# A change to a kernel

A Trainium2 kernel in raw Bass. Each change is traced through the code before it is run; then its result is given, and at the end why.

## The inputs

From the reference program:

~~~python
D_MODEL = 1024
BATCH = 1
SEQ = 1024
DEPTH = 2
CHUNK = 64
Q_BLOCK = 128
N_MIXERS = 2
N_DIFF_LAYERS = (DEPTH + N_MIXERS - 1) // N_MIXERS
N_MLA_LAYERS = DEPTH // N_MIXERS
DA_HEAD_DIM = 64
DA_HEADS = D_MODEL // (2 * DA_HEAD_DIM)
MLA_HEADS = 16
MLA_NOPE = 64
MLA_ROPE = 32
MLA_V = 64
MLA_Q_LORA = 512
MLA_KV_LORA = 256
ROPE_THETA = 10000.0
REL_BUCKETS = 32
REL_MAX_DIST = 128
D_FF = 4 * D_MODEL
DEEPNORM_ALPHA = (2 * DEPTH) ** 0.25
DEEPNORM_BETA = (8 * DEPTH) ** -0.25
LN_EPS = 1e-5
RMS_EPS = 1e-6
kernel_name = 'hybrid_diffattn_mla_deepnorm_adaln_encoder'
F32 = jnp.float32
~~~

The reference program's inputs, by name, type and shape:

~~~text
x: float32 [1, 1024, 1024]
c: float32 [1, 1024]
pos_offset: int32 [1]
ada_w: float32 [2, 1024, 6144]
ada_b: float32 [2, 6144]
ln_g: float32 [2, 2, 1024]
ln_b: float32 [2, 2, 1024]
rel_table: float32 [32, 8]
da_w_qkv: float32 [1, 1024, 3072]
da_w_o: float32 [1, 1024, 1024]
da_lam_q1: float32 [1, 64]
da_lam_k1: float32 [1, 64]
da_lam_q2: float32 [1, 64]
da_lam_k2: float32 [1, 64]
da_subln_w: float32 [1, 128]
mla_w_down: float32 [1, 1024, 800]
mla_q_norm_w: float32 [1, 512]
mla_w_uq: float32 [1, 512, 1536]
mla_kv_norm_w: float32 [1, 256]
mla_w_ukv: float32 [1, 256, 2048]
mla_w_o: float32 [1, 1024, 1024]
ffn_w1: float32 [2, 1024, 4096]
ffn_w2: float32 [2, 4096, 1024]
~~~

## The kernel

This version passes the check below. Parts that the changes do not touch are left out, as marked.

~~~python
import math
from contextlib import ExitStack
import concourse.bass as bass
from concourse import mybir
F32 = mybir.dt.float32
F32R = mybir.dt.float32r
I32 = mybir.dt.int32
ALU = mybir.AluOpType
ACT = mybir.ActivationFunctionType
P = 128
D = 1024
S = 1024
KT = D // P
HALF = 512
NH = S // HALF
NQ = S // P
DEPTH = 2
# ... lines 18 to 20 left out
HD = 64
# ... lines 22 to 32 left out
BW = 512
# ... lines 34 to 38 left out
FF_CHUNKS = D_FF // D
# ... lines 40 to 47 left out
LAST_DOWN = (2 * FF_CHUNKS) * KT
E_WO0 = 0
E_MLP0 = E_WO0 + NH * KT
MLP_PRODUCTS = FF_CHUNKS * 2 * NH * KT
E_LAST = MLP_PRODUCTS - NH * KT
E_DOWN = E_MLP0 + MLP_PRODUCTS
E_WO1 = E_DOWN + NH * DOWN_TILES
E_MLP1 = E_WO1 + NH * KT
# ... lines 56 to 86 left out
def encoder(nc, x, c, pos_offset, ada_w, ada_b, ln_g, ln_b, rel_table, w_qkv, w_o0, lq1, lk1, lq2,
# ... lines 88 to 90 left out
    with ctx:
# ... lines 92 to 95 left out
        def sem(name):
            return ctx.enter_context(nc.semaphore(name))
        with nc.sbuf_tensor("x_rows", [P, KT, S], F32) as xin, nc.sbuf_tensor("bias_row", [P, KT * S], F32) as brow:
            pass
        U = sb("U", [P, 2, KT, S], F32R)
        X = sb("X", [P, KT, S])
        with nc.sbuf_tensor("ada_first", [P, KT, 2 * S], F32) as ada0:
# ... lines 103 to 106 left out
        ada = sb("ada", [P, 2, 2, BW])
        acc = sb("acc", [P, BW])
        tmp = sb("tmp", [P, 4, HALF])
# ... lines 110 to 113 left out
        adab = sb("adab", [P, DEPTH * 48])
# ... lines 115 to 133 left out
        def prob(s): return X[:, 2 * (s % 2), :], X[:, 2 * (s % 2) + 1, :]
        bias = [X[:, 4, :], X[:, 5, :]]
        vT = X[:, 6, :]
        osq, oraw, orstd, ofin = (X[:, 7, i * PAIR:(i + 1) * PAIR] for i in range(4))
        bvec = brow[0:HEADS0, 0:bias_d.shape[1]]
        acc0 = ada[:, :, :, :].rearrange("p a b n -> p (a b n)")
        vT1 = X[:, 5, :]
        sinT, cosT = (ada[:, k, :, :].rearrange("p a n -> p (a n)") for k in range(2))
        obot, osum = X[:, 4, 0:PAIR], X[:, 4, PAIR:2 * PAIR]
        def rope_a(n): return tmp[:, 2 * n, :]
        def rope_b(n): return tmp[:, 2 * n + 1, :]
        prob1 = [X[:, 0, :], X[:, 1, :]]
# ... lines 146 to 148 left out
        def rn_sq(hf): return X[:, 6, hf * HALF:(hf + 1) * HALF]
        def rn_bank(k, hf): return ((MUB, VARB), (TB[:, :], VB[:, :]))[k][hf]
        KR = slice(NOPE, NOPE + ROPE)
        MR = slice(NOPE + ROPE, NOPE + ROPE + NQ)
        PA = [ps("PA0", HALF), ps("PA1", HALF)]
        SC = [ps("SC0", S), ps("SC1", S)]
        TB = ps("TB", HALF)
        VB = ps("VB", HALF)
        def t1_bank(p, ix): return (TB, PA[1])[(13 * p + ix) % 2]
        dense_bank = [PA[0][:, :], PA[1][:, :], SC[0][:, 0:HALF], SC[0][:, HALF:S]]
        def ln_tmp(m, hf):
            if m == 3 or (m != 1 and hf == 1):
# ... lines 161 to 166 stand in the diff
        def half(hf): return slice(hf * HALF, (hf + 1) * HALF)
        consts_in = sem("consts_in"); vecs_in = sem("vecs_in"); x_in = [sem("x_in0"), sem("x_in1")]; rel_in = sem("rel_in")
        w_in = [sem("w_in0"), sem("w_in1")]; w_hi = sem("w_hi"); w_lo = sem("w_lo");
        swap_in = [sem("swap_in0"), sem("swap_in1")]
        ada_in = [sem("ada_in0"), sem("ada_in1")]; ada_macs = sem("ada_macs")
        modp = sem("modp"); mod_done = sem("mod_done")
        d_ready = sem("d_ready"); d_evac = sem("d_evac"); relu_done = sem("relu_done"); h_hi = sem("h_hi")
        h_ready = sem("h_ready")
        ones_set = sem("ones_set"); vec_t = sem("vec_t"); vec_done = sem("vec_done")
        dve_seq = sem("dve_seq"); act_seq = sem("act_seq"); pool_seq = sem("pool_seq")
        lam_e = sem("lam_e"); lam_d = sem("lam_d"); lam_p = sem("lam_p"); lam_set = sem("lam_set")
        sig_e = sem("sig_e");
        bvec_set = sem("bvec_set"); bvec_out = sem("bvec_out"); bias_spread = sem("bias_spread")
        bias_in = [sem("bias_in0"), sem("bias_in1")]; bias_masked = sem("bias_masked")
        xt = sem("xt"); ada0_in = [sem(f"ada0_in{u}") for u in range(KT // 2)]; aff_set = sem("aff_set"); x_hi = sem("x_hi"); x_z = sem("x_z"); x_lo = sem("x_lo")
        z_out = sem("z_out"); z_in = [sem("z_in0"), sem("z_in1")]; zs_out = [sem("zs_out0"), sem("zs_out1")]
        ln_s = sem("ln_s"); ln_mu = sem("ln_mu"); ln_d = sem("ln_d"); ln_q = [sem("ln_q0"), sem("ln_q1")]; ln_a = [sem("ln_a0"), sem("ln_a1")]
# ... lines 184 to 189 stand in the diff
        cq_ready = sem("cq_ready")
        rope_done_k = sem("rope_done_k"); k_dup = sem("k_dup"); o_in = sem("o_in"); o_last = sem("o_last")
        def head_sems(l):
            return {n: sem(f"{n}{l}") for n in (
# ... lines 194 to 197 left out
        A_G, A_B, A_AG, A_AB, A_GATE, A_SUB, A_T = range(7)
# ... lines 199 to 202 left out
        class Seq:
            def __init__(self, eng, s):
                self.eng, self.sem, self.base, self.n = eng, s, 0, 0
            def __call__(self, ins):
                ins.then_inc(self.sem, 1)
                self.n += 1
                self.eng.wait_ge(self.sem, self.base + self.n)
# ... lines 210 to 222 left out
        def _(sp):
# ... lines 224 to 232 left out
            sp.dma_start(tmp[0:96, 0, 0:P], ada_b.rearrange("l (j p) -> (l j) p", p=P)).then_inc(vecs_in, 16)
            sp.dma_start(tmp[0:8, 1, 0:P], c.rearrange("o (j p) -> (o j) p", p=P)).then_inc(vecs_in, 16)
            sp.dma_start(tmp[8:40, 1, 0:P], ln_g.rearrange("l k (j p) -> (l k j) p", p=P)).then_inc(vecs_in, 16)
            sp.dma_start(tmp[40:72, 1, 0:P], ln_b.rearrange("l k (j p) -> (l k j) p", p=P)).then_inc(vecs_in, 16)
            sp.dma_start(tmp[72:73, 1, 0:P], subln_w).then_inc(vecs_in, 16)
            sp.dma_start(tmp[73:77, 1, 0:P], q_norm_w.rearrange("o (j p) -> (o j) p", p=P)).then_inc(vecs_in, 16)
            sp.dma_start(tmp[77:79, 1, 0:P], kv_norm_w.rearrange("o (j p) -> (o j) p", p=P)).then_inc(vecs_in, 16)
            with nc.allow_non_contiguous_dma(reason="256 words"):
                sp.dma_start(lam[0:HEADS0, 4:4 + REL_BUCKETS], rel_table.rearrange("b h -> h b")).then_inc(rel_in, 16)
            for k, v in enumerate((lq1, lk1, lq2, lk2)):
                sp.dma_start(tmp[0:1, 3, k * HD:(k + 1) * HD], v).then_inc(vecs_in, 16)
# ... lines 244 to 249 left out
            sp.dma_start(posi[:, :], pos_offset.rearrange("(o n) -> o n", o=1).to_broadcast([P, 1])).then_inc(pos_in, 16)
# ... lines 251 to 254 left out
            for t in range(KT):
                sp.wait_ge(x_z, NH * (t + 1))
                sp.dma_start(z_d[t, :, :], X[:, t, :]).then_inc(z_out, 16)
# ... lines 258 to 269 left out
            def load_z(hf):
                sp.dma_start(X[:, :, half(hf)], z_d.rearrange("t p s -> p t s")[:, :, half(hf)]).then_inc(z_in[hf], 16)
# ... lines 272 to 313 left out
            def mlp_loads(l, g):
# ... lines 315 to 330 left out
                    with sp.Fori(0, KT // 2) as jp:
                        up_slabs(g + KT, 8 * ch + jp, jp, ch)
                    with sp.Fori(0, KT // 2) as jp:
                        down_slabs(g + 2 * KT, 8 * ch + jp, jp, ch)
                last = FF_CHUNKS - 1
# ... lines 336 to 341 stand in the diff
            mlp_loads(0, G_MLP0)
            wd = w_down.rearrange("(t p) n -> p t n", p=P)
            swap = ((0, ROPE // 2), (ROPE // 2, 0))
            def load_swapped(slot, kt, cols):
                view = raw[:, slot, 0:kt * P].rearrange("p (t n) -> p t n", n=P)
                for dst, src in swap:
                    sp.dma_start(view[:, :, 96 + dst:96 + dst + ROPE // 2], cols(src)).then_inc(swap_in[slot], 16)
            k0_col = Q_LORA + KV_LORA
            for hf in range(NH):
                g = G_DOWN + hf * DOWN_TILES
                for j in range(QT + KVT):
                    load_slab(g + j, 0, w_src(w_down, j, KT), KT)
                    if j == 3:
                        sp.wait_ge(ln_z, KT * (NH + hf + 1))
                        sp.dma_start(z_d.rearrange("t p s -> p t s")[:, :, half(hf)], X[:, :, half(hf)])\
# ... lines 357 to 361 left out
                load_swapped(g_kr % 2, KT, lambda src: wd[:, :, k0_col + src:k0_col + src + ROPE // 2])
            def uq_slab(g0, hi, h):
# ... lines 364 to 368 left out
                load_swapped(slot, QT, lambda src: head[:, :, bass.ds(h * 96 + NOPE + src, ROPE // 2)])
# ... lines 370 to 391 left out
            with sp.Fori(0, HEADS1 // 2 - 1) as i:
                heads1(0, i)
                heads1(1, i)
            heads1(0, HEADS1 // 2 - 1, True)
# ... lines 396 to 409 stand in the diff
            def ada_loads(l, b, nb):
                src = ada_w[l].rearrange("(t p) n -> p t n", p=P)
                for u in range(KT // 2):
                    pool.wait_ge(ada_macs, 8 * nb + 2 * u - 2)
                    pool.dma_start(ada[:, u % 2, :, :],
                                   src[:, 2 * u:2 * u + 2, bass.ds(b * BW, BW)]).then_inc(ada_in[u % 2], 16)
            def bias_load(p, h, k):
                pool.dma_start(bias[p], bias_t[bass.ds(h, 1), :, :].rearrange("a p s -> (a p) s")).then_inc(bias_in[p], 16)
                pool.wait_ge(bias_in[p], 16 * (k + 1))
                half = st[0:CHUNK, 13:14].to_broadcast([CHUNK, CHUNK])
                nc.gpsimd.tensor_tensor(bias[p][0:CHUNK, S - CHUNK:S], half, half, ALU.add)\
                    .then_inc(bias_masked, 1)
            pool.wait_ge(rel_in, 16)
            for n, (r0, r1, b) in enumerate(rel_ranges()):
                ins = nc.gpsimd.tensor_copy(bvec[:, r0 + S - 1:r1 + S - 1],
                                            lam[0:HEADS0, 4 + b:5 + b].to_broadcast([HEADS0, r1 - r0]))
# ... lines 426 to 451 left out
            def residual(m, hf):
                for t in range(KT):
                    pool.wait_ge(ln_u, KT * (NH * m + hf) + t + 1)
                    nc.gpsimd.tensor_scalar(X[:, t, half(hf)], X[:, t, half(hf)], aff[:, A_AG, t:t + 1],
                                            aff[:, A_AB, t:t + 1], ALU.mult, ALU.add).then_inc(ln_z, 1)
# ... lines 457 to 488 left out
            pool.wait_ge(d_evac, E_DOWN)
            eye = ident[MR, MR].unsqueeze(2).to_broadcast([NQ, NQ, CHUNK])
            for k in range(2):
# ... lines 492 to 497 left out
                nc.gpsimd.tensor_scalar(late, eye, MASKED, 1.0, ALU.mult, ALU.mult).then_inc(mask_rows, 1)
# ... lines 499 to 541 left out
        def _(act):
            def split_hi(g0, hi, kt, products, count):
# ... lines 544 to 547 left out
                nc.scalar.activation(W[:, slot, 0, 0:kt * P], raw[:, slot, 0:kt * P], ACT.Copy).then_inc(w_hi, 1)
# ... lines 549 to 553 left out
            nc.scalar.activation(cact[:, :], vec[:, 0:KT], ACT.Exp, scale=-1.0).then_inc(sig_e, 1)
            act.wait_ge(lam_d, 1)
            nc.scalar.activation(lam[0:1, 0:2], lam[0:1, 0:2], ACT.Exp).then_inc(lam_e, 1)
            for n in range(KT * NH):
                t, hf = n // NH, n % NH
                act.wait_ge(xt, n + 1)
                nc.scalar.activation(X[:, t, half(hf)], dense_bank[n % 4], ACT.Copy, scale=ALPHA).then_inc(x_z, 1)
# ... lines 561 to 563 left out
            for n in range(KT * NH):
                t, hf = n % KT, n // KT
                nc.scalar.activation(U[:, 0, t, half(hf)], X[:, t, half(hf)], ACT.Identity, scale=aff[:, A_G, t:t + 1],
                                     bias=modv(0, 0)[:, t:t + 1]).then_inc(x_hi, 1)
            a0 = HS[0]
            def copy_piece0(p, h, piece):
# ... lines 570 to 572 left out
                if j == 1:
                    nc.scalar.activation(vT[:, cols], PA[n0][:, :], ACT.Copy).then_inc(a0["v_evac"], 1)
                    return
                for comp in range(2):
                    src = PA[n0][comp * HD:(comp + 1) * HD, :]
# ... lines 578 to 584 left out
            def copy_t(s, ix, hi_dst, src):
                act.wait_ge(s["t_ready"], ix + 1)
                nc.scalar.activation(hi_dst, src, ACT.Copy).then_inc(s["t_hi"], 1)
# ... lines 588 to 593 left out
            def exps0(h, s):
                n = (s + 1) * P
                act.wait_ge(a0["nm_ready"], NQ * h + s + 1)
                for comp in range(2):
                    w = prob(s)[comp][:, 0:n]
                    nc.scalar.activation(w, w, ACT.Exp, bias=st[:, 4 + comp:5 + comp],
                                         accum_out=st[:, 6 + comp:7 + comp]).then_inc(a0["p_ready"], 1)
            def scale0(h, s):
                act.wait_ge(a0["a_raw"], NQ * h + s + 1)
                w = prob(s)[0][:, 0:(s + 1) * P]
                nc.scalar.activation(w, w, ACT.Copy, scale=st[:, 8:9]).then_inc(a0["a_ready"], 1)
            def a_hi(h, s, part):
                dst, nb = at_group(0, s, part, AT0)
                copy_t(a0, 14 * h + group_of0(s, part), dst, t_psum(nb))
            def rms_of_pair(h, pair):
# ... lines 609 to 612 left out
                nc.scalar.activation(orstd, orstd, ACT.Exp, scale=-0.5).then_inc(a0["r_ready"], 1)
            def out_hi(s, h, pair, rows, src):
# ... lines 615 to 617 left out
                nc.scalar.activation(ostage[0:rows, 0, :].bitcast(F32R), src, ACT.Copy).then_inc(s["o_hi"], 1)
            def out_square(h, pair):
                act.wait_ge(a0["o_ready"], 4 * h + pair + 1)
                nc.scalar.activation(osq, VB[:, 0:PAIR], ACT.Square).then_inc(a0["o_sq"], 1)
# ... lines 622 to 679 left out
            def ln_act(m, hf, step):
                n, scratch = NH * m + hf, ln_tmp(m, hf)
                def square(k):
                    act.wait_ge(ln_d, 2 * n + 1 + k // 2)
                    if k >= 2:
                        act.wait_ge(ln_a[hf], 3 * m + k - 1)
                    dst = scratch[:, 0:2, :] if k == 0 else scratch[:, 2:4, :]
                    nc.scalar.activation(dst, X[:, 2 * k:2 * k + 2, half(hf)], ACT.Square).then_inc(ln_q[hf], 1)
                if step == 1:
                    if m in (1, 3) and hf == 1:
                        act.wait_ge(ln_u if m == 1 else ln_n, KT * n if m == 1 else 4 * n)
                    square(0)
                    square(1)
                elif step == 2:
                    square(2)
                elif step == 3:
                    square(3)
                elif step == 4:
                    act.wait_ge(ln_var, n + 1)
                    nc.scalar.activation(scratch[:, 3, :], ln_banks(m, hf)[1], ACT.Ln, scale=1.0 / D, bias=eps_ln)\
                        .then_inc(ln_l, 1)
                    act.wait_ge(ln_l, n + 1)
                    nc.scalar.activation(scratch[:, 3, :], scratch[:, 3, :], ACT.Exp, scale=-0.5).then_inc(ln_r, 1)
                for t in LN_TILES.get(step, ()):
                    act.wait_ge(ln_n, 4 * n + t // 2 + 1)
                    if m == 3:
                        if KT * hf + t >= 2:
                            act.wait_ge(fin_t, KT * hf + t - 1)
                        nc.scalar.activation(tmp[:, t % 2, :], X[:, t, half(hf)], ACT.Identity,
                                             scale=aff[:, A_G, t:t + 1], bias=aff[:, A_B, t:t + 1]).then_inc(fin_y, 1)
                        continue
                    nc.scalar.activation(U[:, 0, t, half(hf)], X[:, t, half(hf)], ACT.Identity,
                                         scale=aff[:, A_G, t:t + 1], bias=aff[:, A_B, t:t + 1]).then_inc(ln_h, 1)
                    if t >= 2:
                        act.wait_ge(ln_u, KT * n + t - 1)
                    nc.scalar.activation(scratch[:, t % 2, :], X[:, t, half(hf)], ACT.Identity,
                                         scale=aff[:, A_G, t:t + 1], bias=aff[:, A_B, t:t + 1]).then_inc(ln_f, 1)
            def wo_phase(l, g, e, heads_done, count):
                for i in range(WO_SLABS):
                    if i == 0:
                        split_hi(g + 1, 0, KT, heads_done, count)
                    else:
# ... lines 722 to 727 stand in the diff
                    act.wait_ge(d_evac, n - 1)
                    nc.scalar.activation(tmp[:, b, :], bank, ACT.Relu).then_inc(relu_done, 1)
                    act.wait_ge(relu_done, m + 1)
                    nc.scalar.activation(hi, tmp[:, b, :], ACT.Square).then_inc(h_hi, 1)
# ... lines 732 to 734 left out
                def up(ch, jp):
                    for k in range(2):
                        split_hi(g + KT + k + 1, 8 * ch + jp, KT, d_ready, e + 2 * k + 32 * ch + 4 * jp)
# ... lines 738 to 742 left out
                def down(ch, jp):
                    for k in range(2):
                        split_hi(g + 2 * KT + k + 1, 8 * ch + jp, KT, d_ready, e + 16 + 2 * k + 32 * ch + 4 * jp)
                for q in range(NH * KT):
                    split_hi(g + q + 1, 0, KT, d_ready, e + q)
# ... lines 748 to 751 left out
                    if q < KT:
                        ln_act(2 * l, 1, q)
# ... lines 754 to 763 left out
                if l == 0:
                    sine_tables()
                for i in range(NH * KT):
                    if l == 0 or i < NH * KT - 1:
# ... lines 768 to 773 stand in the diff
                nc.scalar.activation(sinT[KR, :], sinT[KR, :], ACT.Sin, scale=cst[KR, P + 1:P + 2]).then_inc(rope_set, 1)
                nc.scalar.activation(cosT[KR, :], cosT[KR, :], ACT.Sin).then_inc(rope_set, 1)
                nc.scalar.preload_act_table_set("natural_log_exp_and_others")
            wo_phase(0, G_WO0, E_WO0, a0["pj_ready"], 6 * HEADS0)
            mlp(0, G_MLP0, E_MLP0)
# ... lines 779 to 781 left out
            def rms(k, hf, tiles):
                act.wait_ge(rn_s, (QT + KVT) * hf + (QT if k == 0 else QT + KVT))
                bank = rn_bank(k, hf)
                nc.scalar.activation(bank, bank, ACT.Ln, scale=1.0 / (tiles * P), bias=eps_rms).then_inc(rn_l, 1)
                act.wait_ge(rn_l, 2 * hf + k + 1)
                nc.scalar.activation(bank, bank, ACT.Exp, scale=-0.5).then_inc(rn_r, 1)
            def latents_hi(hf, t0, t1):
                act.wait_ge(d_ready, E_DOWN + DOWN_TILES * (hf + 1))
                for t in range(t0, t1):
                    act.wait_ge(rn_m, (QT + KVT) * hf + t + 1)
                    nc.scalar.activation(U[:, 0, t, half(hf)], X[:, t, half(hf)], ACT.Copy).then_inc(rn_h, 1)
            def latent_evac(hf, j):
                n = E_DOWN + DOWN_TILES * hf + j
                bank = dense_bank[n % 4]
                act.wait_ge(d_ready, n + 1)
                if j == QT + KVT:
                    act.wait_ge(ln_u, KT * NH * 2)
                    nc.scalar.activation(rope_a(hf)[KR, :], bank[KR, :], ACT.Copy)
                    nc.scalar.activation(rope_b(hf)[KR, :], bank[96:96 + ROPE, :], ACT.Copy).then_inc(d_evac, 1)
                    return
                if j == 0:
                    act.wait_ge(zs_out[hf], 16)
                    act.wait_ge(d_evac, E_DOWN)
                else:
                    act.wait_ge(rn_s, (QT + KVT) * hf + j)
                nc.scalar.activation(rn_sq(hf), bank, ACT.Square).then_inc(rn_q, 1)
                nc.scalar.activation(X[:, j, half(hf)], bank, ACT.Copy).then_inc(d_evac, 1)
# ... lines 809 to 833 left out
            def copy_piece(p, h, piece, bank):
# ... lines 835 to 837 left out
                if kv:
                    nc.scalar.activation(vT1[NOPE:P, cols], bank[NOPE:P, :], ACT.Copy).then_inc(a1["v_evac"], 1)
                dst = (k1 if kv else q1)(p, 0)
                nc.scalar.activation(dst[0:NOPE, cols], bank[0:NOPE, :], ACT.Copy, scale=1.0 if kv else SCALE1)\
                    .then_inc(a1["pj_hi"], 1)
            def exp1(h, s):
                n = (s + 1) * P
                act.wait_ge(a1["nm_ready"], NQ * h + s + 1)
                nc.scalar.activation(prob1[s % 2][:, 0:n], SC[s % 2][:, 0:n], ACT.Exp, bias=neg_max(s),
                                     accum_out=row_sum(s)).then_inc(a1["p_ready"], 1)
            def p_hi(h, p, s, part):
                ix = group_of(s, part)
                dst, nb = at_group(0, s, part, at1(s // 2))
# ... lines 851 to 853 left out
            def out_bottom(h, pair):
                act.wait_ge(a1["o_ready"], 4 * h + pair + 1)
                nc.scalar.activation(obot[0:VD, :], VB[VD:P, 0:PAIR], ACT.Copy).then_inc(a1["o_sq"], 1)
# ... lines 857 to 893 left out
                heads1(1, i)
            heads1(0, HEADS1 // 2 - 1, True)
            heads1(1, HEADS1 // 2 - 1, True)
            out_bottom(HEADS1 - 1, 3)
# ... lines 898 to 905 stand in the diff
            def split_lo(g0, hi, kt):
                slot = g0 % 2
                dve.wait_ge(w_hi, g0 + 2 * hi + 1)
                nc.vector.tensor_tensor(W[:, slot, 1, 0:kt * P], raw[:, slot, 0:kt * P],
                                        W[:, slot, 0, 0:kt * P].bitcast(F32), ALU.subtract).then_inc(w_lo, 1)
            def ada_mac(nb, t):
# ... lines 912 to 914 left out
                src, by = ada[:, slot, t % 2, :], cact[:, t:t + 1]
                if t == 0:
                    dve.wait_ge(modp, nb)
                    ins = nc.vector.tensor_scalar(acc[:, :], src, by, None, ALU.mult)
                else:
                    dve.wait_ge(ada_macs, 8 * nb + t)
                    ins = nc.vector.scalar_tensor_tensor(acc[:, :], src, by, acc[:, :], ALU.mult, ALU.add)
                ins.then_inc(ada_macs, 1)
            def mod_add(nb, cols):
                dve.wait_ge(modp, nb + 1)
                nc.vector.tensor_tensor(mod[:, cols], VB[:, HALF - 4:HALF], adab[:, cols], ALU.add).then_inc(mod_done, 1)
# ... lines 926 to 930 left out
            nc.vector.tensor_copy(adab[:, :], TB[:, 0:96])
            nc.vector.tensor_copy(vec[:, :], TB[:, 96:175]).then_inc(vec_done, 1)
            dve.wait_ge(vecs_in, 16 * 11)
            for k in range(2):
                q = tmp[0:1, 3, 2 * k * HD:(2 * k + 1) * HD]
                kk = tmp[0:1, 3, (2 * k + 1) * HD:(2 * k + 2) * HD]
                ins = nc.vector.tensor_tensor_reduce(out=acc[0:1, k * HD:(k + 1) * HD], in0=q, in1=kk, scale=1.0,
                                                     scalar=0.0, op0=ALU.mult, op1=ALU.add, accum_out=lam[0:1, k:k + 1])
# ... lines 939 to 963 left out
            nc.vector.tensor_tensor(mod[:, 0:16], VB[:, HALF - 16:HALF], adab[:, 0:16], ALU.add).then_inc(mod_done, 4)
            dve.wait_ge(mod_done, 4)
            own(nc.vector.tensor_scalar(aff[:, A_T, :], modv(0, 1), 1.0, None, ALU.add))
            nc.vector.tensor_scalar(aff[:, A_G, :], aff[:, A_T, :], 1.0 / ALPHA, None, ALU.mult).then_inc(aff_set, 1)
# ... lines 968 to 984 left out
            def lo_t(s, ix, dst, src, hi_ap):
                dve.wait_ge(s["t_hi"], ix + 1)
                nc.vector.tensor_tensor(dst, src, hi_ap.bitcast(F32), ALU.subtract).then_inc(s["t_evac"], 1)
# ... lines 988 to 992 left out
            def a_lo(h, s, part):
                dst, nb = at_group(1, s, part, AT0)
                lo_t(a0, 14 * h + group_of0(s, part), dst, TB[:, 0:nb * P].rearrange("p (b q) -> p b q", q=P),
                     at_group(0, s, part, AT0)[0])
            def max0(h, p, s):
                n = (s + 1) * P
                for comp in range(2):
                    dve.wait_ge(a0["s_ready"], 2 * (NQ * h + s) + comp + 1)
                    nc.vector.memset(st[:, 16 + comp:17 + comp], 0.0)
                    nc.vector.tensor_tensor_reduce(out=prob(s)[comp][:, 0:n], in0=SC[comp][:, 0:n],
                                                   in1=bias[p][:, S - n:S], scale=1.0, scalar=-3e38, op0=ALU.add,
                                                   op1=ALU.max, accum_out=st[:, comp:comp + 1]).then_inc(a0["s_max"], 1)
                dve.wait_ge(a0["s_max"], 2 * (NQ * h + s + 1))
                nc.vector.tensor_scalar(st[:, 4:6], st[:, 0:2], -1.0, None, ALU.mult).then_inc(a0["nm_ready"], 1)
            def lo_piece0(p, h, piece):
# ... lines 1008 to 1010 left out
                for comp in range(2):
                    own_rows, other = slice(comp * HD, (comp + 1) * HD), slice((1 - comp) * HD, (2 - comp) * HD)
                    src = PA[n0][own_rows, :]
# ... lines 1014 to 1031 left out
            def heads0(h0, i, last=False):
# ... lines 1033 to 1037 left out
                for s in range(NQ):
# ... lines 1039 to 1051 left out
                    nc.vector.scalar_tensor_tensor(prob(s)[0][:, 0:n], prob(s)[1][:, 0:n], st[:, 10:11],
                                                   prob(s)[0][:, 0:n], ALU.mult, ALU.add).then_inc(a0["a_raw"], 1)
# ... lines 1054 to 1126 left out
            def gated_add(n, bank, j, hf):
                dve.wait_ge(d_ready, n + 1)
# ... lines 1129 to 1133 left out
                nc.vector.scalar_tensor_tensor(tile, bank, by, tile, ALU.mult, ALU.add).then_inc(d_evac, 1)
            def ln_add(n, j, hf):
                if j == 0:
                    return
                dve.wait_ge(d_evac, n + 1)
                first = X[:, 0, half(hf)] if j == 1 else ln_sum[hf]
                ins = nc.vector.tensor_tensor(ln_sum[hf], first, X[:, j, half(hf)], ALU.add)
                if j < KT - 1:
                    own(ins)
                else:
                    ins.then_inc(ln_s, 1)
            def ln_dve(m, hf, step):
                n, scratch = NH * m + hf, ln_tmp(m, hf)
                def center(k):
                    tiles = X[:, 4 * k:4 * k + 4, half(hf)]
                    nc.vector.tensor_tensor(tiles, tiles, ln_sum[hf].unsqueeze(1).to_broadcast([P, 4, HALF]),
                                            ALU.subtract).then_inc(ln_d, 1)
                def add_squares(k):
                    dve.wait_ge(ln_q[hf], 4 * m + k + 1)
                    if k > 1:
                        dve.wait_ge(ln_a[hf], 3 * m + k - 1)
                    nc.vector.tensor_tensor(scratch[:, 0:2, :], scratch[:, 0:2, :], scratch[:, 2:4, :], ALU.add)\
                        .then_inc(ln_a[hf], 1)
                if step == 0:
                    if hf == 0:
                        affine(m)
                    dve.wait_ge(ln_mu, n + 1)
                    nc.vector.tensor_scalar(ln_sum[hf], ln_banks(m, hf)[0], 1.0 / D, None, ALU.mult).then_inc(ln_m, 1)
                    dve.wait_ge(ln_m, n + 1)
                    center(0)
                elif step == 1:
                    center(1)
                elif step == 2:
                    add_squares(1)
                    add_squares(2)
                elif step == 3:
                    add_squares(3)
                elif step == 4:
                    dve.wait_ge(ln_r, n + 1)
                    for k in range(4):
                        tiles = X[:, 2 * k:2 * k + 2, half(hf)]
                        nc.vector.tensor_tensor(tiles, tiles, scratch[:, 3, :].unsqueeze(1).to_broadcast([P, 2, HALF]),
                                                ALU.mult).then_inc(ln_n, 1)
                for t in LN_TILES.get(step, ()):
                    if m == 3:
                        f = KT * hf + t
                        dve.wait_ge(fin_t, f + 1)
                        if f >= 2:
                            dve.wait_ge(fin_out[f % 2], 16 * (f // 2))
                        nc.vector.tensor_copy(tmp[:, 2 + t % 2, :], ln_banks(m, hf)[t % 2]).then_inc(fin_e, 1)
                        continue
                    dve.wait_ge(ln_h, KT * n + t + 1)
                    dve.wait_ge(ln_f, KT * n + t + 1)
                    nc.vector.tensor_tensor(U[:, 1, t, half(hf)], scratch[:, t % 2, :], U[:, 0, t, half(hf)].bitcast(F32),
                                            ALU.subtract).then_inc(ln_u, 1)
            def wo_phase(l, g, e):
                dve.wait_ge(mod_done, BLOCKS * (l + 1))
                gate(l, 2)
                for i in range(WO_SLABS):
# ... lines 1193 to 1195 left out
                            dve.wait_ge(z_in[hf], 16 * (l + 1))
                        gated_add(e + i - 1, dense_bank[(e + i - 1) % 4], j, hf)
                    split_lo(g + i + 1, 0, KT)
                    if i:
# ... lines 1200 to 1205 stand in the diff
                def squared_relu(n, m, b, bank, hi, lo):
                    dve.wait_ge(relu_done, m + 1)
                    nc.vector.scalar_tensor_tensor(tmp[:, 2 + b, :], bank, 0.0, tmp[:, b, :], ALU.max, ALU.mult)\
                        .then_inc(d_evac, 1)
                    dve.wait_ge(d_evac, n + 1)
                    dve.wait_ge(h_hi, m + 1)
                    nc.vector.tensor_tensor(lo, tmp[:, 2 + b, :], hi.bitcast(F32), ALU.subtract).then_inc(h_ready, 1)
# ... lines 1213 to 1235 left out
                for q in range(NH * KT):
# ... lines 1237 to 1241 left out
                    if q == 0:
                        ln_add(e - 1, KT - 1, 1)
                    if q < KT:
                        ln_dve(2 * l, 1, q)
# ... lines 1246 to 1256 left out
                    up(FF_CHUNKS - 1, jp)
                for i in range(NH * KT):
                    n, hf, j = e + E_LAST + i - 1, (i - 1) // KT, (i - 1) % KT
                    if i:
# ... lines 1261 to 1268 stand in the diff
            mlp(0, G_MLP0, E_MLP0)
            def norm_latents(k, hf, t0, t1, w0):
                dve.wait_ge(rn_r, 2 * hf + k + 1)
                for t in range(t0, t1):
                    tile = X[:, t, half(hf)]
                    nc.vector.scalar_tensor_tensor(tile, tile, vec[:, w0 + t - t0:w0 + t - t0 + 1], rn_bank(k, hf),
                                                   ALU.mult, ALU.mult).then_inc(rn_m, 1)
            def latents_lo(hf, t0, t1):
                for t in range(t0, t1):
                    dve.wait_ge(rn_h, (QT + KVT) * hf + t + 1)
                    nc.vector.tensor_tensor(U[:, 1, t, half(hf)], X[:, t, half(hf)], U[:, 0, t, half(hf)].bitcast(F32),
                                            ALU.subtract).then_inc(cq_ready, 1)
            for i in range(NH * DOWN_TILES + 1):
# ... lines 1282 to 1289 left out
                if i == 0:
                    ln_add(E_DOWN - 1, KT - 1, 1)
                if i < DOWN_TILES:
                    ln_dve(1, 1, i)
                if i == DOWN_TILES - 1:
                    ln_dve(1, 1, DOWN_TILES)
# ... lines 1296 to 1303 left out
            def lo_piece(p, h, piece, bank):
# ... lines 1305 to 1316 left out
                nc.vector.scalar_tensor_tensor(rope_b(n0)[KR, :], bank[96:96 + ROPE, :], SCALE1, sinT[KR, cols],
                                               ALU.mult, ALU.mult).then_inc(a1["r_in"], 1)
# ... lines 1319 to 1328 left out
            def p_lo(h, p, s, part):
                ix = group_of(s, part)
                dst, nb = at_group(1, s, part, at1(s // 2))
# ... lines 1332 to 1335 left out
            def sum_out(h, pair):
                dve.wait_ge(a1["o_sq"], 4 * h + pair + 1)
                dve.wait_ge(a1["o_lo"], 4 * h + pair)
                nc.vector.tensor_tensor(osum[0:VD, :], VB[0:VD, 0:PAIR], obot[0:VD, :], ALU.add).then_inc(a1["o_sum"], 1)
# ... lines 1340 to 1379 left out
                heads1(0, i)
                heads1(1, i)
            heads1(0, HEADS1 // 2 - 1, True)
            heads1(1, HEADS1 // 2 - 1, True)
            sum_out(HEADS1 - 1, 3)
# ... lines 1385 to 1393 stand in the diff
            def product(bank, slot, moving, cols, kts, first, last):
                for kt in kts:
                    for a, b in SPLIT:
                        ins = mm(bank, W[:, slot, a, kt * P:(kt + 1) * P], moving(b, kt)[:, cols],
                                 start=kt == first and (a, b) == SPLIT[0], stop=kt == last and (a, b) == SPLIT[-1])
                return ins
            def transpose_to(out_ap, in_ap):
                n = in_ap.shape[0]
                r0 = 0 if n == P else (NOPE if n == P - NOPE else 0)
                return nc.tensor.transpose(out_ap, in_ap, ident[r0:r0 + n, r0:r0 + n])
            pe.wait_ge(consts_in, 16)
            pe.wait_ge(vecs_in, 16 * 11)
            transpose_to(TB[:, 0:96], tmp[0:96, 0, 0:P])
            transpose_to(TB[:, 96:175], tmp[0:79, 1, 0:P]).then_inc(vec_t, 1)
            pe.wait_ge(ones_set, 1)
            pe.wait_ge(lam_set, 1)
            mm(VB[:, 0:1], ones[0:1, :], lam[0:1, 2:3], start=True, stop=True).then_inc(lam_p, 1)
            def mod_block(nb):
                pe.wait_ge(ada_macs, 8 * nb + 8)
                for k in range(4):
                    ins = mm(VB[:, HALF - 4 + k:HALF - 3 + k], acc[:, k * P:(k + 1) * P], ones[:, 0:1],
                             start=True, stop=True)
                ins.then_inc(modp, 1)
            for n in range(KT * NH):
# ... lines 1418 to 1422 left out
                for q in range(4):
                    ins = transpose_to(dense_bank[n % 4][:, q * P:(q + 1) * P], xin[:, 4 * hf + q, t * P:(t + 1) * P])
# ... lines 1425 to 1485 left out
            def square_sum(h, pair):
                pe.wait_ge(a0["o_sq"], 4 * h + pair + 1)
                mm(VB[:, PAIR:2 * PAIR], ones[:, :], osq, start=True, stop=True).then_inc(a0["ms_ready"], 1)
# ... lines 1489 to 1553 left out
            def dense(g0, hi, ev, bank0, moving, ready):
                pe.wait_ge(w_lo, g0 + 2 * hi + 1)
                for hf in range(NH):
                    ready(hf)
                    pe.wait_ge(d_evac, ev + hf - 3)
                    ins = product(dense_bank[(bank0 + hf) % 4], g0 % 2, moving, half(hf), range(KT), 0, KT - 1)
                    ins.then_inc(d_ready, 1)
            def half_product(g, n, moving, hf, tile_ready=None, between=None):
                pe.wait_ge(w_lo, g + 1)
                if n >= 4:
                    pe.wait_ge(d_evac, n - 3)
                for kt in range(KT):
                    if kt == KT // 2 and between is not None:
                        between()
                    if tile_ready is not None:
                        pe.wait_ge(ln_u, tile_ready + kt + 1)
                    ins = product(dense_bank[n % 4], g % 2, moving, half(hf), (kt,), 0, KT - 1)
                ins.then_inc(d_ready, 1)
            def h_tile(b, kt):
                return H_mlp[:, b, kt, :]
            def ln_mean(m, hf):
                pe.wait_ge(ln_s, NH * m + hf + 1)
                mm(ln_banks(m, hf)[0], ones[:, :], ln_sum[hf], start=True, stop=True).then_inc(ln_mu, 1)
            def ln_variance(m, hf):
                pe.wait_ge(ln_a[hf], 3 * m + 3)
                for k in range(2):
                    ins = mm(ln_banks(m, hf)[1], ones[:, :], ln_tmp(m, hf)[:, k, :], start=k == 0, stop=k == 1)
                ins.then_inc(ln_var, 1)
            def finish(hf, t):
                f = KT * hf + t
                pe.wait_ge(fin_y, f + 1)
                if t >= 2:
                    pe.wait_ge(fin_e, f - 1)
# ... lines 1587 to 1592 stand in the diff
                    for i in range(2):
                        if kts[0] == 0:
                            pe.wait_ge(w_lo, g + i + 1)
                            if e:
                                pe.wait_ge(d_evac, e + i - 3)
# ... lines 1598 to 1600 left out
                        if kts[0]:
                            ins.then_inc(d_ready, 1)
                for i in range(2, WO_SLABS):
                    if i == KT + 4:
                        ln_variance(2 * l, 0)
                    half_product(g + i, e + i, u_tile, i // KT,
                                 between=(lambda: ln_mean(2 * l, 0)) if i == KT else None)
            def mlp(l, g, e):
                m = 2 * l
                for i in range(NH * KT):
                    if i == 4:
                        ln_variance(m, 1)
                    half_product(g + i, e + i, u_tile, i // KT,
                                 tile_ready=KT * (NH * m + i // KT) if i % KT == 0 else None,
                                 between=(lambda: ln_mean(m, 1)) if i == 0 else None)
# ... lines 1616 to 1618 left out
                def down(ch, jp):
                    for k in range(2):
                        dense(g + 2 * KT + k, 8 * ch + jp, e + 16 + 2 * k + 32 * ch + 4 * jp, e + 2 * k, h_tile,
# ... lines 1622 to 1633 left out
                for i in range(NH * KT):
                    hf = i // KT
                    if i % KT == 0:
                        pe.wait_ge(h_ready, 64 * l + 63 + hf)
                    if i == KT + 4:
                        ln_variance(m + 1, 0)
# ... lines 1640 to 1649 stand in the diff
                hf, j = i // DOWN_TILES, i % DOWN_TILES
                if i == 4:
                    ln_variance(1, 1)
                half_product(G_DOWN + i, E_DOWN + i, u_tile, hf, tile_ready=KT * (2 + hf) if j == 0 else None,
                             between=(lambda: ln_mean(1, 1)) if i == 0 else None)
# ... lines 1655 to 1662 left out
            def proj1(g0, hi, h, piece, bank):
                kv, n0 = piece % 2, piece // 2
                cols = slice(n0 * HALF, (n0 + 1) * HALF)
# ... lines 1666 to 1673 left out
            def scores1(h, p, s):
# ... lines 1675 to 1680 left out
                for c0 in range(0, n, HALF):
# ... lines 1682 to 1738 left out
            for piece in range(4):
                pe.wait_ge(cq_ready, (QT, QT + KVT, 2 * QT + KVT, 2 * (QT + KVT))[piece])
                if piece < 2:
                    pe.wait_ge(d_evac, E_WO1 - 1 + piece)
# ... lines 1743 to 1752 left out
            heads1(0, HEADS1 // 2 - 1, True)
            heads1(1, HEADS1 // 2 - 1, True)
            values1(HEADS1 - 1, 3)
            wo_phase(1, G_WO1, E_WO1)
# ... lines 1757 to 1766 stand in the diff
SQUEEZED = {"da_w_qkv", "da_w_o", "mla_w_down", "mla_w_uq", "mla_w_ukv", "mla_w_o"}
def shape_constants():
    import numpy as np
    out = np.zeros((P, P + 2), np.float32)
# ... lines 1771 to 1777 left out
def kernel(**inputs):
# ... lines 1779 to 1791 left out
    out = nc.dram_tensor("out_x", [1, S, D], F32, kind="ExternalOutput").ap()
    o_d = nc.dram_tensor("attention_out", [D, 2, S], F32, kind="Internal").ap()
# ... lines 1794 to 1799 left out
~~~

## The check

Each version is built for the chip and then run in the instruction-level simulator with its race detector on. The run must end, and the outputs must be finite and agree with the reference within bounds. A version can fail by a data race, a semaphore race, a deadlock, NaN or inf, wrong values, a read of memory that it has not written, or a refusal by the build. The simulator fills memory that was never written with NaN and refuses most reads of bytes that still belong to an earlier tile.

## Change 1, to the kernel above

~~~diff
--- before.py
+++ after.py
@@ -161,6 +161,12 @@
                 return ada[:, :, :, :].rearrange("p a b n -> p (a b) n")
             return tmp
         ln_sum = [ostage[:, :, :].rearrange("p a n -> p (a n)"), acc[:, :]]
+        rows_y = xin[:, 0:4, :]
+        rows_g, rows_b = xin[:, 4, :], xin[:, 5, :]
+        rows_out = brow[:, :].rearrange("p (q s) -> p q s", q=KT)
+        row_sums, row_mean = adab[:, 0:4 * KT].rearrange("p (t q) -> p t q", q=4), adab[:, 32:36]
+        row_sq, row_inv1 = adab[:, 36:40], adab[:, 40:44]
+        def row_bank(t): return (TB, VB)[t % 2]
         eps_ln, eps_rms = st[:, 11:12], st[:, 12:13]
         MUB, VARB = SC[1][:, 0:HALF], SC[1][:, HALF:S]
         def ln_banks(m, hf): return (TB[:, :], VB[:, :]) if hf else (MUB, VARB)
@@ -184,6 +190,8 @@
         ln_var = sem("ln_var"); ln_r = sem("ln_r"); ln_n = sem("ln_n"); ln_h = sem("ln_h"); ln_u = sem("ln_u")
         ln_z = sem("ln_z")
         fin_y = sem("fin_y"); fin_t = sem("fin_t"); fin_e = sem("fin_e"); fin_out = [sem("fo0"), sem("fo1")]
+        row_in = sem("row_in"); row_t = sem("row_t"); row_y = sem("row_y"); row_s = sem("row_s"); row_m = sem("row_m")
+        row_q = sem("row_q"); row_l = sem("row_l"); row_r = sem("row_r"); row_c = sem("row_c"); row_e = sem("row_e"); row_out = sem("row_out")
         pos_set = sem("pos_set"); rope_arg = sem("rope_arg"); rope_set = sem("rope_set")
         ln_l = sem("ln_l"); ln_m = sem("ln_m"); ln_f = sem("ln_f"); mask_rows = sem("mask_rows"); pos_in = sem("pos_in"); rn_l = sem("rn_l")
         rn_q = sem("rn_q"); rn_s = sem("rn_s"); rn_m = sem("rn_m"); rn_r = sem("rn_r"); rn_h = sem("rn_h")
@@ -336,6 +344,10 @@
                 with sp.Fori(0, KT // 2) as jp:
                     up_slabs(g + KT, 8 * last + jp, jp, last)
                 for hf in range(NH):
+                    if l == 1 and hf == 1:
+                        sp.wait_ge(d_ready, E_MLP1 + E_LAST)
+                        for dst, src in ((rows_g, ln_g), (rows_b, ln_b)):
+                            sp.dma_start(dst, src[1, 1:2, :].to_broadcast([P, D])).then_inc(row_in, 16)
                     with sp.Fori(0, KT // 2) as jp:
                         down_slabs(g + (2 + hf) * KT, 8 * last + jp, jp, last)
             wo_phase(0, w_o0, G_WO0)
@@ -396,14 +408,16 @@
             heads1(1, HEADS1 // 2 - 1, True)
             wo_phase(1, w_o1, G_WO1)
             mlp_loads(1, G_MLP1)
-            for n in range(KT * NH):
-                hf, t = n // KT, n % KT
-                sp.wait_ge(fin_e, n + 1)
-                sp.dma_start(out[0, hf * HALF:(hf + 1) * HALF, t * P:(t + 1) * P]
-                             .rearrange("(q p) d -> p q d", p=P),
-                             tmp[:, 2 + n % 2, :].rearrange("p (q d) -> p q d", d=P)).then_inc(fin_out[n % 2], 16)
+            for t in range(KT):
+                sp.wait_ge(fin_e, t + 1)
+                sp.dma_start(out[0, 0:HALF, t * P:(t + 1) * P].rearrange("(q p) d -> p q d", p=P),
+                             tmp[:, 2 + t % 2, :].rearrange("p (q d) -> p q d", d=P)).then_inc(fin_out[t % 2], 16)
+            for q in range(4):
+                sp.wait_ge(row_e, q + 1)
+                sp.dma_start(out[0, HALF + q * P:HALF + (q + 1) * P, :], rows_out[:, q, :]).then_inc(row_out, 16)
             for k in range(2):
-                sp.wait_ge(fin_out[k], 16 * KT)
+                sp.wait_ge(fin_out[k], 8 * KT)
+            sp.wait_ge(row_out, 16 * 4)
         @block.gpsimd
         def _(pool):
             own = Seq(pool, pool_seq)
@@ -722,6 +736,10 @@
                         split_hi(g + i + 1, 0, KT, d_ready, e + i)
                     if i >= KT:
                         ln_act(2 * l, 0, i - KT)
+            def row_copy(t):
+                act.wait_ge(row_t, t + 1)
+                nc.scalar.activation(rows_y[:, :, t * P:(t + 1) * P],
+                                     row_bank(t)[:, :].rearrange("p (q d) -> p q d", d=P), ACT.Copy).then_inc(row_y, 1)
             def mlp(l, g, e):
                 def squared_relu(n, m, b, bank, hi):
                     act.wait_ge(d_ready, n + 1)
@@ -768,6 +786,8 @@
                         split_hi(g + LAST_DOWN + i + 1, 0, KT, d_ready, e + E_LAST + i)
                     if i >= KT:
                         ln_act(2 * l + 1, 0, i - KT)
+                    if l == 1 and i > KT:
+                        row_copy(i - KT - 1)
             def sine_tables():
                 act.wait_ge(rope_arg, NH)
                 nc.scalar.preload_act_table_set("trig_and_small")
@@ -898,8 +918,16 @@
             out_hi(a1, HEADS1 - 1, 3, VD, osum[0:VD, :])
             wo_phase(1, G_WO1, E_WO1, a1["pj_ready"], 4 * HEADS1)
             mlp(1, G_MLP1, E_MLP1)
-            for step in range(KT):
-                ln_act(3, 1, step)
+            row_copy(KT - 1)
+            act.wait_ge(row_m, 1)
+            for q in range(4):
+                nc.scalar.activation(ada[:, q % 2, :, :].rearrange("p b n -> p (b n)"), rows_y[:, q, :], ACT.Square,
+                                     bias=row_mean[:, q:q + 1], accum_out=row_sq[:, q:q + 1]).then_inc(row_q, 1)
+                act.wait_ge(row_q, q + 1)
+                nc.scalar.activation(row_inv1[:, q:q + 1], row_sq[:, q:q + 1], ACT.Ln, scale=1.0 / D, bias=eps_ln)\
+                    .then_inc(row_l, 1)
+                act.wait_ge(row_l, q + 1)
+                nc.scalar.activation(row_inv1[:, q:q + 1], row_inv1[:, q:q + 1], ACT.Exp, scale=-0.5).then_inc(row_r, 1)
         @block.vector
         def _(dve):
             own = Seq(dve, dve_seq)
@@ -1200,6 +1228,10 @@
                         ln_add(e + i - 1, j, hf)
                     if i >= KT:
                         ln_dve(2 * l, 0, i - KT)
+            def row_sum1(t):
+                dve.wait_ge(row_t, t + 1)
+                nc.vector.tensor_reduce(row_sums[:, t, :], row_bank(t)[:, :].rearrange("p (q d) -> p q d", d=P),
+                                        mybir.AxisListType.X, ALU.add).then_inc(row_s, 1)
             def last_half_tile(n):
                 gated_add(n, dense_bank[n % 4], KT - 1, 1)
             def mlp(l, g, e):
@@ -1261,8 +1293,10 @@
                         gated_add(n, dense_bank[n % 4], j, hf)
                     if l == 0 or i < NH * KT - 1:
                         split_lo(g + LAST_DOWN + i + 1, 0, KT)
-                    if i:
+                    if i and not (l == 1 and hf == 1):
                         ln_add(n, j, hf)
+                    if l == 1 and i > KT + 1:
+                        row_sum1(i - KT - 2)
                     if i >= KT:
                         ln_dve(2 * l + 1, 0, i - KT)
             wo_phase(0, G_WO0, E_WO0)
@@ -1385,9 +1419,27 @@
             wo_phase(1, G_WO1, E_WO1)
             mlp(1, G_MLP1, E_MLP1)
             last_half_tile(E_MLP1 + MLP_PRODUCTS - 1)
-            ln_add(E_MLP1 + MLP_PRODUCTS - 1, KT - 1, 1)
-            for step in range(KT):
-                ln_dve(3, 1, step)
+            row_sum1(KT - 2)
+            row_sum1(KT - 1)
+            dve.wait_ge(row_s, KT)
+            own(nc.vector.tensor_reduce(row_mean, row_sums.rearrange("p t q -> p q t"), mybir.AxisListType.X, ALU.add))
+            nc.vector.tensor_scalar(row_mean, row_mean, -1.0 / D, None, ALU.mult).then_inc(row_m, 1)
+            dve.wait_ge(row_m, 1)
+            dve.wait_ge(row_in, 32)
+            dve.wait_ge(row_y, KT)
+            def row_center(q):
+                nc.vector.scalar_tensor_tensor(rows_out[:, q, :], rows_y[:, q, :], row_mean[:, q:q + 1], rows_g,
+                                               ALU.add, ALU.mult).then_inc(row_c, 1)
+            def row_scale(q):
+                dve.wait_ge(row_r, q + 1)
+                dve.wait_ge(row_c, q + 1)
+                nc.vector.scalar_tensor_tensor(rows_out[:, q, :], rows_out[:, q, :], row_inv1[:, q:q + 1], rows_b,
+                                               ALU.mult, ALU.add).then_inc(row_e, 1)
+            row_center(0)
+            for q in range(1, 4):
+                row_center(q)
+                row_scale(q - 1)
+            row_scale(3)
         @block.tensor
         def _(pe):
             mm = nc.tensor.matmul
@@ -1587,6 +1639,14 @@
                 for q in range(4):
                     ins = transpose_to(ln_banks(3, hf)[t % 2][:, q * P:(q + 1) * P], tmp[:, t % 2, q * P:(q + 1) * P])
                 ins.then_inc(fin_t, 1)
+            def row_turn(t):
+                pe.wait_ge(d_evac, E_MLP1 + MLP_PRODUCTS - KT + t + 1)
+                if t >= 2:
+                    pe.wait_ge(row_y, t - 1)
+                    pe.wait_ge(row_s, t - 1)
+                for q in range(4):
+                    ins = transpose_to(row_bank(t)[:, q * P:(q + 1) * P], X[:, t, HALF + q * P:HALF + (q + 1) * P])
+                ins.then_inc(row_t, 1)
             def wo_phase(l, g, e):
                 pe.wait_ge(o_in, 32 * (l + 1))
                 for kts in (range(0, KT - 1), range(KT - 1, KT)):
@@ -1640,10 +1700,14 @@
                     if l == 1 and i >= KT + 6:
                         for t in ((0, 1), (3, 4))[i - KT - 6]:
                             finish(0, t)
-                    half_product(g + LAST_DOWN + i, e + E_LAST + i, h_tile, hf,
-                                 between=(lambda: ln_mean(m + 1, 0)) if i == KT else
-                                 (lambda: finish(0, 2)) if l == 1 and i == KT + 6 else
-                                 (lambda: finish(0, 5)) if l == 1 and i == KT + 7 else None)
+                    def between():
+                        if i == KT:
+                            ln_mean(m + 1, 0)
+                        if l == 1 and i > KT:
+                            row_turn(i - KT - 1)
+                        if l == 1 and i >= KT + 6:
+                            finish(0, 2 + 3 * (i - KT - 6))
+                    half_product(g + LAST_DOWN + i, e + E_LAST + i, h_tile, hf, between=between)
             wo_phase(0, G_WO0, E_WO0)
             mlp(0, G_MLP0, E_MLP0)
             for i in range(NH * DOWN_TILES):
@@ -1757,10 +1821,7 @@
             mlp(1, G_MLP1, E_MLP1)
             for t in (6, 7):
                 finish(0, t)
-            ln_mean(3, 1)
-            ln_variance(3, 1)
-            for t in range(KT):
-                finish(1, t)
+            row_turn(KT - 1)
 INPUTS = ["x", "c", "pos_offset", "ada_w", "ada_b", "ln_g", "ln_b", "rel_table", "da_w_qkv", "da_w_o", "da_lam_q1",
           "da_lam_k1", "da_lam_q2", "da_lam_k2", "da_subln_w", "mla_w_down", "mla_q_norm_w", "mla_w_uq",
           "mla_kv_norm_w", "mla_w_ukv", "mla_w_o", "ffn_w1", "ffn_w2"]
~~~

### Trace

1. The diff, hunk by hunk.
- Aliases: `rows_y`, `rows_g`, `rows_b` in `xin`; `rows_out` in `brow`; `row_sums`, `row_mean`, `row_sq`, `row_inv1` in `adab[:, 0:44]`; `row_bank(t)` = TB or VB.
- New semaphores `row_in` to `row_out`.
- SP: two broadcast loads of 1024 words before the last eight down slabs; the output loop becomes 8 column stores plus 4 row stores.
- ScalarE: `row_copy(i - KT - 1)` for i = 9..15, then `row_copy(7)` and the row statistics in place of `ln_act(3, 1, ...)`.
- VectorE: `row_sum1` for i = 10..15, then t = 6, 7; the half-1 `ln_add` goes; new mean, center and scale operations.
- TensorE: `row_turn(t)` in `between`; the half-1 `ln_mean`, `ln_variance` and `finish` go.

2. Aliased space. `x_rows` and `bias_row` are 32 KiB each per partition and close before `U` (64 KiB) opens, so `xin` sits on `U[:, 0]` and `brow` on `U[:, 1]`. Does anything still read U? FF_CHUNKS is 4, so MLP_PRODUCTS = 128 and E_LAST = 112. The remaining 16 products use `h_tile`. SP waits `d_ready >= E_MLP1 + E_LAST`, so every up product has ended before the gain rows land in U. `row_copy` waits on `row_t`, which TensorE raises later still. The definition of `H_mlp` is left out. Nothing printed puts it inside U.

3. Loads and slab order. The new SP wait stands after the hf = 0 slabs and needs only products 0..111. None of those needs an hf = 1 slab, so this wait closes no cycle. The two loads add 32 to `row_in`, and VectorE waits for the full 32. `src[1, 1:2, :].to_broadcast([P, D])` has a DRAM source of shape [1, D], which is a plain repeated source.

4. `adab` has 96 words and its new use ends at 44. Its printed reader is `mod_add` on VectorE, and layer 1's `wo_phase` waits `mod_done >= BLOCKS * (l + 1)` before this. ScalarE writes words 36..43 only after `row_m`. No printed reader conflicts.

5. Indices of `row_turn`. E_DOWN = 16 + 128 = 144, E_WO1 = 158 and E_MLP1 = 174. `row_turn(0)` waits `d_evac >= 174 + 128 - 8 + 1 = 295`, which is the count after product 294, i = 8, tile 0 of half 1. `row_turn(5)` waits 300, product i = 13. `row_turn(7)` waits 302, raised by `last_half_tile`. The tile is complete each time.

6. Banks. Dense products use PA0, PA1 and both halves of SC0, and `ln_banks(3, 0)` uses SC1. TB and VB were last used by norm 2, half 1, whose readers precede `ln_u` and so the up products of half 1. For t >= 2 the waits `row_y >= t - 1` and `row_s >= t - 1` mean copy and sum t - 2 are finished before the bank is rewritten.

7. Do the three engines wait in a circle? At i = 9, `row_turn(0)` needs the evacuation of product 8, the first act of VectorE trip 9; trip 8 needs `ln_mu`, given inside PE trip 8. At i = 12, `row_turn(3)` needs product 11 evacuated, before the `ln_r` wait of that trip. At i = 14, `row_turn(5)` stands before `finish(0, 2)` and needs the evacuation in VectorE trip 14. That trip follows `ln_dve(3, 0, 5)`, which waits `fin_t` for the tiles of `LN_TILES[5]`. With tiles (0, 1) those come from the two finishes before product 14, and nothing circles. With tile 2 in that step it would circle. The `LN_TILES` line is left out, so this stays undecided and carries no verdict.

8. Do ScalarE and VectorE read one bank together? `row_copy(t)` and `row_sum1(t)` both wait only `row_t >= t + 1`. For t = 0 the copy is in ScalarE trip 9, and the sum in VectorE trip 10 after `split_lo`, whose `w_hi` comes from ScalarE trip 10. That orders them through t = 4. VectorE trip 15 has no `split_lo`, so copy and sum 5 are unordered. Sum 6 is likewise unordered with copy 6. For t = 7 both are released by the same `row_t = 8`, on all partitions of VB. The Trainium skill's PSUM page says that two engines reading the same bank and quadrant at once collide, reads against reads included. Whether the race detector counts two reads is not shown.

9. The ScalarE tail:
`row_copy(KT - 1)`
`act.wait_ge(row_m, 1)`
`nc.scalar.activation(ada[:, q % 2, :, :]..., rows_y[:, q, :], ACT.Square, bias=row_mean...)`.
`row_copy(7)` writes `rows_y[:, :, 896:1024]`, and the Square for q = 0 reads `rows_y[:, 0, 0:1024]`. Does `row_m` imply that the copy has landed? Backwards: `row_m` follows `dve.wait_ge(row_s, KT)`; `row_s` = 8 follows `row_sum1(7)`, which waits `row_t >= 8`; `row_turn(7)` waits `row_y >= 6`. So only copies 0..5 are covered. VectorE's `dve.wait_ge(row_y, KT)` comes after the instruction that raises `row_m`, so it adds nothing. ScalarE never waits on `row_y`.

10. Is issue order on ScalarE enough? The VectorE page of the Trainium skill says that a read after a write on the same engine is not safe without a semaphore, measured also for a ScalarE accumulator output used by the next operation. The kernel itself waits after each such pair: `act.wait_ge(relu_done, m + 1)` between Relu and Square, `act.wait_ge(ln_l, n + 1)` between Ln and Exp, and the new `row_q` and `row_l` waits. The read of copies 6 and 7 has no such wait: a write and a read of the same SBUF bytes that nothing orders, on every schedule.

11. The remaining tail. Square outputs to `ada` follow `row_m`, which comes after VectorE's last use of scratch row 3. Alternate q reuse one slot, separated by `row_q`. `row_mean` is built with `own` before the in-place scale, then `row_m` is waited. `row_center` has waits for `row_in` and `row_y`; `row_scale` has `row_r` and `row_c`; the stores have `row_e`. The arithmetic is (y - mean)·g·inv + b, the same norm. Columns drain at `8 * KT` = 64 = 16 · 4 per slot, which matches 8 stores over two slots.

12. Weighing. The values look right, and space and the remaining operands raise nothing. The unordered write and read of `rows_y` on ScalarE is certain from printed lines. The shared read of TB and VB for t = 5, 6 and 7 points the same way and can be met slightly earlier. The possible cycle at i = 14 depends on a left-out line. The forecast is a data race reported in the tail of the last norm.

Verdict before the run: it fails with a data race (chance of passing: 12 in 100).

### Result

The version failed with a data race.

~~~text
PsumBankConflict: PSUM bank conflict (core 0): DVE READ(VB) and the earlier Activation READ(VB) both use PSUM bank 7, partitions 0-31, and nothing orders them: the earlier instruction is Activation instruction #1859 and engine DVE is only synchronized with Activation instructions through #1858.
Prior Instruction I-4996 : ACT Activation wait:S[row_t]>=6 out=[dt.float32@x_rows_set+640:[[8192, 128], [1024, 4], [1, 128]]] in=[dt.float32@VB_set:[[512, 128], [1, 512]], 0, 1, 0] func=ActivationFunctionType.Copy  update:S[row_y]++1
Current Instruction I-9663 : DVE TensorReduce wait:S[row_t]>=6 out=[dt.float32@adab_set+20:[[96, 128], [1, 4]]] in=[dt.float32@VB_set:[[512, 128], [128, 4], [1, 128]]] op=AluOpType.add axis=AxisListType.X  update:S[row_s]++1
~~~

## Trying a fix

Step 8 found it: I-4996 is `row_copy(5)` and I-9663 `row_sum1(5)`, both released by `row_t` >= 6 on bank 7 (VB); DVE knows Activation only through #1858, not #1859. Each sum must follow its copy. Steps 9 and 10's missing `row_y` wait is mended too.

~~~diff
--- before.py
+++ after.py
@@ -920,4 +920,5 @@
             mlp(1, G_MLP1, E_MLP1)
             row_copy(KT - 1)
+            act.wait_ge(row_y, KT)
             act.wait_ge(row_m, 1)
             for q in range(4):
@@ -1231,4 +1232,5 @@
             def row_sum1(t):
                 dve.wait_ge(row_t, t + 1)
+                dve.wait_ge(row_y, t + 1)
                 nc.vector.tensor_reduce(row_sums[:, t, :], row_bank(t)[:, :].rearrange("p (q d) -> p q d", d=P),
                                         mybir.AxisListType.X, ALU.add).then_inc(row_s, 1)
~~~

Sum t now starts after copy t has ended, and `row_turn(t + 2)` already waits for both, so TB and VB have one user at a time. `row_y` = 8 also orders the last copies before Square. The new waits need copy t from ScalarE trip t + 9, while sum t stands in VectorE trip t + 10 or the tail; a circle through the left-out `LN_TILES` looks unlikely. A later fault in the unrun tail is the main risk. Chance of passing: 84 in 100.

The patched version passed the check.

The run confirms that ordering sum t behind copy t ends the conflict; the patched version was not run on a chip. It cures the fault, giving up the overlap of the two reads. The opposite order, `row_copy` behind `row_s`, would circle through `split_lo`. The wait before Square is spare: `row_m` already follows `row_y` = 8. "trip t + 9" is false for copy 7, which stands after `mlp`. "looks unlikely" guessed at `LN_TILES`.

## Why change 1 failed

The deciding rule is in the Trainium skill's PSUM page and in the message: two engines may not access one bank and quadrant unordered, reads against reads included. By that page a chip would be harmed too when the reads overlap: an error status and wrong data. The chip case was not run.

Before the change VectorE alone read the turned tiles of half 1, and its `ln_r` wait put ScalarE's Ln read of VB first.

The trace in hindsight. The forecast was right, but by a cause ranked second. Step 8 found the exact pair, "copy and sum 5 are unordered", and left open whether reads count; the message settles that they do.

Step 12 put the `rows_y` hazard first and expected a race "reported in the tail of the last norm". The stop came inside the product loop, at VectorE trip 15, before the tail.

The fault of steps 9 and 10 (copies 6 and 7 before Square) was not reached and not run alone. The patched version lacks it.

Step 7 rested on the left-out `LN_TILES` line; the pass of the patched version, with the same `row_turn` and `finish` order, shows no such cycle. Step 2 rested on the unseen `H_mlp`. Step 4 named `mod_add` as the printed reader of `adab`, but the first add into `mod[:, 0:16]` reads `adab[:, 0:16]` too; VectorE waits for it with `dve.wait_ge(mod_done, 4)` before the new sums, so nothing changes.

To carry over. When a change lets a second engine access the same bank and quadrant of PSUM, even only to read, check that waits order the two accesses on every trip, above all the last one, where a guarded call such as `split_lo` and its wait drop out.
